# A change to a kernel

A Trainium2 kernel in raw Bass. Each change is traced through the code before it is run; then its result is given, and at the end why.

## The inputs

From the reference program:

~~~python
D_MODEL = 2048
BATCH = 1
SEQ = 256
DEPTH = 1
DEC_BATCH = 8
DEC_SEQ = 4
PAST_LEN = 1024
PAGE_SIZE = 128
ATTN_WIDTH = D_MODEL // 2
SSM_WIDTH = D_MODEL - ATTN_WIDTH
HEAD_DIM = 64
N_HEADS = ATTN_WIDTH // HEAD_DIM
N_KV_HEADS = 4
Q_PER_KV = N_HEADS // N_KV_HEADS
KV_WIDTH = N_KV_HEADS * HEAD_DIM
WINDOW = 128
BLOCK = 128
SSM_GROUP = 16
N_SSM_GROUPS = SSM_WIDTH // SSM_GROUP
STATE_DIM = 64
D_FF = 4 * D_MODEL
PROJ_WIDTH = ATTN_WIDTH + 2 * KV_WIDTH + SSM_WIDTH
EPS = 1e-6
NEG_INF = -1e30
DT_MIN = 1e-3
DT_MAX = 1e-1
kernel_name = 'hymba_swa_sink_s5_step'
_drawn_inputs = setup_inputs
def setup_inputs(seed: int = 0) -> dict:
    key = jax.random.key(seed)
    ks = jax.random.split(key, 32)
    f32 = jnp.float32
    nrm = lambda k, shape, s: jax.random.normal(k, shape, f32) * s
    gain = lambda k, shape: 1.0 + 0.05 * jax.random.normal(k, shape, f32)
    L = DEPTH
    G, P, H = N_SSM_GROUPS, STATE_DIM, SSM_GROUP
    a_im_base = math.pi * jnp.arange(P, dtype=f32)
    return {
        'x_prompt': nrm(ks[0], (BATCH, SEQ, D_MODEL), 1.0),
        'x_sample': nrm(ks[1], (DEC_BATCH, DEC_SEQ, D_MODEL), 1.0),
        'cache_k': nrm(ks[2], (L, DEC_BATCH, WINDOW, N_KV_HEADS, HEAD_DIM), 1.0),
        'cache_v': nrm(ks[3], (L, DEC_BATCH, WINDOW, N_KV_HEADS, HEAD_DIM), 1.0),
        'state_ssm_re': nrm(ks[4], (L, DEC_BATCH, G, P), 0.3),
        'state_ssm_im': nrm(ks[5], (L, DEC_BATCH, G, P), 0.3),
        'attn_norm_g': gain(ks[6], (L, D_MODEL)),
        'w_in': nrm(ks[7], (L, D_MODEL, PROJ_WIDTH), D_MODEL ** -0.5),
        'q_norm_g': gain(ks[8], (L, HEAD_DIM)),
        'k_norm_g': gain(ks[9], (L, HEAD_DIM)),
        'attn_sinks': nrm(ks[10], (L, N_HEADS), 1.0),
        'ssm_A_re': -0.5 + 0.01 * jax.random.normal(ks[11], (L, G, P), f32),
        'ssm_A_im': a_im_base + 0.01 * jax.random.normal(ks[12], (L, G, P), f32),
        'ssm_log_dt': jax.random.uniform(ks[13], (L, G), f32, math.log(DT_MIN), math.log(DT_MAX)),
        'ssm_B_re': nrm(ks[14], (L, G, P, H), (2 * H) ** -0.5),
        'ssm_B_im': nrm(ks[15], (L, G, P, H), (2 * H) ** -0.5),
        'ssm_C_re': nrm(ks[16], (L, G, H, P), (2 * P) ** -0.5),
        'ssm_C_im': nrm(ks[17], (L, G, H, P), (2 * P) ** -0.5),
        'ssm_D': nrm(ks[18], (L, SSM_WIDTH), 1.0),
        'w_glu': nrm(ks[19], (L, SSM_WIDTH, SSM_WIDTH), SSM_WIDTH ** -0.5),
        'b_glu': nrm(ks[20], (L, SSM_WIDTH), 0.01),
        'attn_out_g': gain(ks[21], (L, ATTN_WIDTH)),
        'ssm_out_g': gain(ks[22], (L, SSM_WIDTH)),
        'w_out': nrm(ks[23], (L, D_MODEL, D_MODEL), D_MODEL ** -0.5),
        'mlp_norm_g': gain(ks[24], (L, D_MODEL)),
        'w_mlp_up': nrm(ks[25], (L, D_MODEL, D_FF), D_MODEL ** -0.5),
        'w_mlp_down': nrm(ks[26], (L, D_FF, D_MODEL), D_FF ** -0.5),
    }
def setup_inputs(seed=0):
    import zlib
    import numpy as np
    out = dict(_drawn_inputs(seed))
    spreads = {}
    factors = {'q_norm_g': 2.949, 'ssm_A_re': 18.937, 'b_glu': 24.761}
    for name, (base, spread) in spreads.items():
        noise = np.random.default_rng([zlib.crc32(name.encode()), seed]).standard_normal(out[name].shape)
        drawn = base * np.exp(spread * noise) if base else spread * noise
        out[name] = __import__('jax').numpy.asarray(drawn.astype(out[name].dtype))
    for name, factor in factors.items():
        out[name] = (out[name] * factor).astype(out[name].dtype)
    return out
~~~

## The kernel

This version passes the check below. Parts that the changes do not touch are left out, as marked.

~~~python
from contextlib import ExitStack
import concourse.bass as bass
import numpy as np
from concourse import mybir
F32 = mybir.dt.float32
F32R = mybir.dt.float32r
ALU = mybir.AluOpType
ACT = mybir.ActivationFunctionType
AX = mybir.AxisListType
D_MODEL, SEQ, DEC_BATCH, DEC_SEQ = 2048, 256, 8, 4
ATTN_WIDTH = SSM_WIDTH = D_MODEL // 2
HEAD_DIM, N_KV_HEADS, Q_PER_KV, WINDOW = 64, 4, 4, 128
# ... lines 13 to 15 left out
N_GROUPS = SSM_WIDTH // SSM_GROUP
D_FF = 4 * D_MODEL
EPS = 1e-6
P = 128
SAMPLE = DEC_BATCH * DEC_SEQ
TOK = SEQ + SAMPLE
KT = D_MODEL // P
QT = ATTN_WIDTH // P
PAIRS = N_GROUPS // 2
CHUNK = 32
NCHUNK = TOK // CHUNK
LAST_CHUNK = SEQ // CHUNK - 1
HALF_PAIRS = PAIRS // 2
# ... lines 29 to 67 left out
    return sum(FULLS.get(name, 1) for name, _ in UNITS[:unit + 1] if name not in STEPS_AT_END and name != "none")
def evacuations(unit):
    return sum(n for _, n in UNITS[unit % 2:unit + 1:2]) + len(
        range(N_UNITS + (unit - N_UNITS) % 2, unit + 1, 2))
SMALL = {}
def _small_columns():
    at = 0
    for name, width in (("g_in", KT), ("g_mlp", KT), ("g_attn", QT), ("g_ssm", QT), ("d_skip", QT),
                        ("b_glu", QT), ("g_q", 1), ("g_k", 1), ("sink_rows", 2),
                        ("sinks", N_HEADS), ("a_re", PAIRS), ("a_im", PAIRS), ("log_dt", PAIRS), ("eps", 1),
                        ("h0", 2 * PAIRS * DEC_BATCH)):
        SMALL[name] = slice(at, at + width)
# ... lines 80 to 82 left out
CONST = {"ones": slice(0, 128), "ident": slice(128, 256), "head_mean": slice(256, 384),
         "delta": slice(384, 768)}
# ... lines 85 to 87 left out
def build_program(nc, ins, outs):
    ctx = ExitStack()
    with ctx:
        place = [16512]
        def sb(name, cols, dt=F32, at=None):
            if at is None:
                at = place[0]
                place[0] += -(-4 * cols // 32) * 32
                assert place[0] <= 229344, place[0]
            return nc.alloc_sbuf_tensor_at(name, [P, cols], dt, offset=at), at
        def sem(name):
            return ctx.enter_context(nc.semaphore(name))
        T4 = OUTS * TOK
        HALF_COLS = HALF_PAIRS * CHUNK
        PAIR_COLS = PAIRS * CHUNK
        w_raw, _ = sb("w_raw", SLOTS * STEP_COLS)
        w_hi, at_wh = sb("w_hi", SLOTS * STEP_COLS, F32R)
        w_lo, at_wl = sb("w_lo", SLOTS * STEP_COLS, F32R)
        h_t, _ = sb("h_t", KT * TOK)
        mov_a, at_a = sb("mov_a", KT * 2 * TOK, F32R)
        mov_b, at_b = sb("mov_b", KT * 2 * TOK, F32R)
        u_t, at_u = sb("u_t", QT * TOK)
# ... lines 110 to 116 stand in the diff
        turn_1, _ = sb("turn_1", 2 * 2 * TOK)
        small, _ = sb("small", N_SMALL)
        const, _ = sb("const", N_CONST)
        r_b, _ = sb("r_b", TOK)
        r_s, _ = sb("r_s", TOK)
        ssq, _ = sb("ssq", TOK)
        ssq_s, _ = sb("ssq_s", TOK)
        stat, _ = sb("stat", 81)
        last_0, _ = sb("last_0", 2 * HALF_PAIRS * 9)
        last_1, _ = sb("last_1", 2 * HALF_PAIRS * 9)
        tables, _ = sb("tables", 4 * PAIR_COLS, at=at_wh)
        turn_0, _ = sb("turn_0", 2 * 2 * TOK, at=at_wl)
        decay, _ = sb("decay", PAIR_COLS, at=at_wl + 4608)
        decay_s, _ = sb("decay_s", PAIR_COLS, at=at_wl + 4608 + 4096)
        carry_e, _ = sb("carry_e", 4 * PAIRS, at=at_wl + 4608 + 8192)
        carry_p, _ = sb("carry_p", 4 * HALF_PAIRS, at=at_wl + 4608 + 8192 + 512)
        disc, _ = sb("disc", 14 * PAIRS, at=at_wl + 4608 + 8192 + 768)
        x_g, _ = sb("x_g", KT * TOK, at=at_a)
        at_a2 = at_a + 4 * KT * TOK
        x_sq, _ = sb("x_sq", KT * TOK, at=at_a2)
# ... lines 137 to 143 stand in the diff
        pt_samp, _ = sb("pt_samp", 512, at=at_a + 8192 + 2560)
        pt_new, _ = sb("pt_new", 512, at=at_a + 8192 + 2560 + 2048)
        sample_bias, _ = sb("sample_bias", 4 * SAMPLE_KEYS, at=at_a + 8192 + 2560 + 2048 + 2048)
        s_head, _ = sb("s_head", 2 * 4 * 384, at=at_a2)
        q_blk, _ = sb("q_blk", 2 * DEC_BATCH * 32, at=at_a2 + 12288)
        pt_head, _ = sb("pt_head", 2 * 4 * 384, at=at_b + 4 * KT * TOK)
        gate, _ = sb("gate", QT * TOK, at=at_bw)
        sq_a1, _ = sb("sq_a1", T4, at=at_bw + 4 * QT * TOK)
        t_b, _ = sb("t_b", 2 * T4, at=at_q)
        s_relu, _ = sb("s_relu", 2 * T4, at=at_u)
        psum = ctx.enter_context(nc.psum_tensor("psum", [P, 8, 512], F32))
# ... lines 155 to 161 left out
        a4 = mov_a[:, :].rearrange("p (k h t) -> p k h t", h=2, t=TOK)
        b4 = mov_b[:, :].rearrange("p (k h t) -> p k h t", h=2, t=TOK)
        xg3 = x_g[:, :].rearrange("p (k t) -> p k t", t=TOK)
        xsq3 = x_sq[:, :].rearrange("p (k t) -> p k t", t=TOK)
        u3 = u_t[:, :].rearrange("p (k t) -> p k t", t=TOK)
        q3 = q_t[:, :].rearrange("p (k t) -> p k t", t=TOK)
# ... lines 168 to 174 stand in the diff
        vc3 = v_cache[:, :].rearrange("p (n c) -> p n c", n=DEC_BATCH)
        kc4 = k_cache[:, :].rearrange("p (g n s) -> p g n s", g=2, s=WINDOW)
        ss3 = s_samp[:, :].rearrange("p (b s) -> p b s", b=4)
        pts = pt_samp[:, :].rearrange("p (g n h c) -> p g n h c", g=2, n=DEC_BATCH, h=2)
        ptn = pt_new[:, :].rearrange("p (g n h c) -> p g n h c", g=2, n=DEC_BATCH, h=2)
        sh4 = s_head[:, :].rearrange("p (u b s) -> p u b s", u=2, b=4)
# ... lines 181 to 185 left out
        qb4 = q_blk[:, :].rearrange("p (g n c) -> p g n c", g=2, n=DEC_BATCH)
        last4 = [t[:, :].rearrange("p (r j n) -> p r j n", r=2, n=9) for t in (last_0, last_1)]
        disc3 = disc[:, :].rearrange("p (k j) -> p k j", j=PAIRS)
# ... lines 189 to 193 left out
        st5 = states[:, :].rearrange("p (c r j s) -> p c r j s", c=NCHUNK, r=2, s=CHUNK)
        turn4 = [t[:, :].rearrange("p (c r n) -> p c r n", c=NCHUNK, r=2) for t in (turn_0, turn_1)]
        ot5 = out_turn[:, :].rearrange("p (u r c n) -> p u r c n", u=2, r=2, c=NCHUNK)
        ot6 = out_turn[:, :].rearrange("p (u r c j s) -> p u r c j s", u=2, r=2, c=NCHUNK, s=CHUNK)
        tab4 = tables[:, :].rearrange("p (k j s) -> p k j s", k=4, s=CHUNK)
# ... lines 199 to 201 left out
        dec3 = decay[:, :].rearrange("p (j s) -> p j s", s=CHUNK)
        decs3 = decay_s[:, :].rearrange("p (j s) -> p j s", s=CHUNK)
        decs4 = decay_s[:, :].rearrange("p (j n i) -> p j n i", n=DEC_BATCH, i=DEC_SEQ)
        DT, AR, TH, TC, K0, K1, MAG, SIN, COS, ABR, ABI, CR, CI, TMP = range(14)
        T_COS, T_SIN, T_RE, T_IM = range(4)
# ... lines 207 to 209 left out
        def over_tiles(ap, n):
            return ap.unsqueeze(1).to_broadcast([P, n, TOK])
        def banks(unit, n=OUTS, cols=TOK):
            b = 4 * (unit % 2)
            return psum[:, b:b + n, 0:cols]
# ... lines 215 to 221 left out
        h0_loaded = sem("h0_loaded")
        ones_loaded = sem("ones_loaded")
        const_loaded = sem("const_loaded")
        b_loaded = sem("b_loaded")
# ... lines 226 to 245 left out
        h0_turned = sem("h0_turned")
# ... lines 247 to 300 left out
        def _(sp):
            def load_step(n):
                if n >= S_SPLIT + SLOTS:
                    sp.wait_ge(lo_split[n % SLOTS], (n - S_SPLIT) // SLOTS)
                elif n >= SLOTS:
                    sp.wait_ge(step_used, n - SLOTS + 1)
                sp.dma_start(raw3[:, n % SLOTS, :], ins["w"][n, :, :]).then_inc(raw_loaded[n % SLOTS], 16)
            first = SMALL["h0"].start
            sp.dma_start(small[:, 0:first], ins["small"][:, 0:first]).then_inc(small_loaded, 16)
            sp.dma_start(raw4[:, 0, 0, :], ins["w"][0, :, 0:STEP_N]).then_inc(w_first, 16)
            sp.dma_start(raw4[:, 0, 1, :], ins["w"][0, :, STEP_N:STEP_COLS]).then_inc(raw_loaded[0], 16)
            load_step(1)
            sp.dma_start(h_t[:, 2 * TOK:T4], ins["x"][:, 2 * TOK:T4]).then_inc(x_loaded[0], 16)
            for k in range(1, 4):
                if k > 1:
                    load_step(k)
                sp.dma_start(h_t[:, k * T4:(k + 1) * T4], ins["x"][:, k * T4:(k + 1) * T4]) \
                    .then_inc(x_loaded[k], 16)
            sp.dma_start(const[:, CONST["ones"]], ins["const"][:, CONST["ones"]]).then_inc(ones_loaded, 16)
            load_step(4)
            sp.dma_start(small[:, first:N_SMALL], ins["small"][:, first:N_SMALL]).then_inc(h0_loaded, 16)
            load_step(5)
            sp.dma_start(b_w[:, :], ins["b"][:, :]).then_inc(b_loaded, 16)
            for n in range(6, S_U1 + 2):
                load_step(n)
            rest = slice(CONST["ident"].start, N_CONST)
            sp.dma_start(const[:, rest], ins["const"][:, rest]).then_inc(const_loaded, 16)
            sp.dma_start(c_w[:, :], ins["c"][:, :]).then_inc(c_loaded, 16)
            for n in range(S_U1 + 2, S_U1 + 6):
                load_step(n)
            sp.dma_start(outs["kc"][:, :, :, :],
                         ins["kc"].rearrange("p (g n s) -> p g n s", g=2, s=WINDOW)[:, :, :, DEC_SEQ:WINDOW]) \
# ... lines 333 to 335 left out
            sp.dma_start(outs["vc"][:, :, :], ins["vc"][:, DEC_SEQ:WINDOW, :]).then_inc(stored, 16)
            sp.wait_ge(last_copied, 4)
            sp.dma_start(outs["last"][0, :, :], last_0[:, :]).then_inc(stored, 16)
            for n in range(S_Q0 + 6, S_GLU + 2):
                load_step(n)
            sp.wait_ge(k_ready, 1)
            sp.dma_start(outs["kv"][:, :], kv_t[:, :]).then_inc(stored, 16)
            for n in range(S_GLU + 2, S_GLU + SLOTS):
                load_step(n)
            unit_full(sp, UNIT["g_q1"])
            sp.dma_start(k_cache[:, :], ins["kc"][:, :]).then_inc(kc_loaded, 16)
            sp.dma_start(sample_bias[:, :], ins["sample_bias"][:, :]).then_inc(bias_loaded, 16)
            for n in range(S_SPLIT, S_SPLIT + 2):
                load_step(n)
            unit_full(sp, UNIT["ssc"])
            sp.dma_start(vc3, ins["vc"].rearrange("n s c -> s n c")).then_inc(vc_loaded, 16)
            sp.wait_ge(last_copied, 8)
            sp.dma_start(outs["last"][1, :, :], last_1[:, :]).then_inc(stored, 16)
# ... lines 354 to 357 left out
            with sp.Fori(0, (N_STEPS - S_MLP) // SLOTS) as i:
                for s in range(SLOTS):
                    sp.wait_ge(lo_split[s], i + (S_MLP - S_SPLIT) // SLOTS)
                    sp.dma_start(raw3[:, s, :],
                                 ins["w"][bass.ds(i * SLOTS + (S_MLP + s), 1), :, :].rearrange("o p n -> p (o n)")) \
                        .then_inc(raw_loaded[s], 16)
            for g in range(3):
                sp.wait_ge(added, 4 * (N_BLOCKS - 1) + g + 1)
                sp.dma_start(outs["y"][:, g * T4:(g + 1) * T4], h_t[:, g * T4:(g + 1) * T4]) \
                    .then_inc(stored, 16)
            for o in range(OUTS):
                sp.wait_ge(last_ready, o + 1)
                tile = slice((12 + o) * TOK, (13 + o) * TOK)
                sp.dma_start(outs["y"][:, tile], h_t[:, tile]).then_inc(stored, 16)
            sp.wait_ge(stored, 16 * (5 + 3 + OUTS))
        @block.scalar
        def _(act):
# ... lines 375 to 394 left out
            act.dma_start(h_t[:, 0:TOK], ins["x"][:, 0:TOK]).then_inc(x_first, 16)
            act.dma_start(h_t[:, TOK:2 * TOK], ins["x"][:, TOK:2 * TOK]).then_inc(x_second, 16)
            act.wait_ge(small_loaded, 16)
            nc.scalar.activation(disc3[:, DT, :], small[:, SMALL["log_dt"]], ACT.Exp).then_inc(disc_fun, 1)
# ... lines 399 to 401 left out
            nc.scalar.activation(disc3[:, MAG, :], disc3[:, AR, :], ACT.Exp).then_inc(disc_fun, 1)
            nc.scalar.activation(disc[:, SIN * PAIRS:(COS + 1) * PAIRS],
                                 disc[:, TH * PAIRS:(TC + 1) * PAIRS], ACT.Sin).then_inc(disc_fun, 1)
# ... lines 405 to 409 left out
            rho = disc3[:, MAG, :]
            nc.scalar.activation(dec3[:, :, 1:CHUNK], rho.unsqueeze(2).to_broadcast([P, PAIRS, CHUNK - 1]), ACT.Copy) \
                .then_inc(decay_filled, 1)
            for i in range(1, DEC_SEQ):
                nc.scalar.activation(decs4[:, :, :, i], rho.unsqueeze(2).to_broadcast([P, PAIRS, DEC_BATCH]),
# ... lines 415 to 418 left out
            def move_u(half, q):
                src, dst = u3[:, 4 * half + q, :], au3[:, q, :]
                nc.scalar.activation(dst[64:128, :], src[0:64, :], ACT.Copy)
                nc.scalar.activation(dst[0:64, :], src[64:128, :], ACT.Copy).then_inc(u_moved, 1)
# ... lines 423 to 438 left out
            nc.scalar.activation(v_tok[:, 0:512], psum[:, b0 + 2, 0:512], ACT.Copy).then_inc(evacuated[u % 2], 1)
# ... lines 440 to 490 left out
            def sample_pt_out():
# ... lines 492 to 494 left out
                nc.scalar.activation(pt_samp[:, :], psum[:, b0, 0:512], ACT.Copy).then_inc(evacuated[u % 2], 1)
                nc.scalar.activation(pt_new[0:SAMPLE, :], psum[0:SAMPLE, b0 + 1, 0:512], ACT.Copy) \
                    .then_inc(evacuated[u % 2], 1)
            def gate_out(m):
# ... lines 499 to 501 left out
                for o in range(4):
                    done = nc.scalar.activation(gate3[:, 4 * m + o, :], banks(u)[:, o, :], ACT.Tanh,
                                                bias=gain_column("b_glu", 4 * m + o), scale=0.5)
                done.then_inc(evacuated[u % 2], 1)
# ... lines 506 to 600 left out
        def _(dve):
            own = [0]
            def link(ins_):
                own[0] += 1
                ins_.then_inc(dve_done, 1)
            def linked():
                dve.wait_ge(dve_done, own[0])
# ... lines 608 to 615 left out
            def tt(out, x, y, op):
                return nc.vector.tensor_tensor(out, x, y, op)
# ... lines 618 to 634 left out
            link(nc.vector.scalar_tensor_tensor(both, turns, pi_hi - two_pi, both, ALU.mult, ALU.add))
            linked()
            nc.vector.tensor_scalar(both, both, 3.1415925, -3.1415925, ALU.min, ALU.max).then_inc(disc_arg, 1)
            inv, tmp = disc3[:, K0, :], disc3[:, K1, :]
# ... lines 639 to 641 left out
            link(tt(inv, inv, tmp, ALU.add))
# ... lines 643 to 645 left out
            sin_cos = disc3[:, SIN:COS + 1, :]
            link(tt(disc3[:, TH:TC + 1, :], sin_cos, sin_cos, ALU.mult))
            linked()
            link(tt(disc3[:, TH, :], disc3[:, TH, :], disc3[:, TC, :], ALU.add))
            linked()
            link(nc.vector.tensor_scalar(disc3[:, TH, :], disc3[:, TH, :], -0.5, 1.5, ALU.mult, ALU.add))
            linked()
            link(tt(sin_cos, sin_cos, disc3[:, TH, :].unsqueeze(1).to_broadcast([P, 2, PAIRS]), ALU.mult))
            linked()
            abr, abi, cr, ci, am1 = (disc3[:, k, :] for k in (ABR, ABI, CR, CI, TMP))
            link(nc.vector.tensor_copy(tab4[:, T_COS, :, 0], disc3[:, COS, :]))
            link(nc.vector.tensor_copy(tab4[:, T_SIN, :, 0], disc3[:, SIN, :]))
            link(tt(abr, disc3[:, MAG, :], disc3[:, COS, :], ALU.mult))
            link(tt(abi, disc3[:, MAG, :], disc3[:, SIN, :], ALU.mult))
            linked()
            n = 1
            while n < CHUNK:
                old = tab4[:, T_COS:T_SIN + 1, :, 0:n]
                parts = [prod[:, k * 1024:k * 1024 + 64 * n].rearrange("p (r j s) -> p r j s", r=2, s=n)
                         for k in range(2)]
                for k in range(2):
                    base = tab4[:, T_COS + k, :, n - 1].unsqueeze(1).unsqueeze(3).to_broadcast([P, 2, PAIRS, n])
                    link(tt(parts[k], old, base, ALU.mult))
                linked()
                link(tt(tab4[:, T_COS, :, n:2 * n], parts[0][:, 0, :, :], parts[1][:, 1, :, :], ALU.subtract))
                grown = tt(tab4[:, T_SIN, :, n:2 * n], parts[0][:, 1, :, :], parts[1][:, 0, :, :], ALU.add)
                if 2 * n == CHUNK:
# ... lines 673 to 678 left out
            def fold(tiles, total, first, signal):
                link(tt(tiles[:, 0:2, :], tiles[:, 0:2, :], tiles[:, 2:4, :], ALU.add))
                linked()
                if first:
                    tt(total[:, :], tiles[:, 0, :], tiles[:, 1, :], ALU.add).then_inc(signal, 1)
                    return
                link(tt(tiles[:, 0, :], tiles[:, 0, :], tiles[:, 1, :], ALU.add))
                linked()
                tt(total[:, :], total[:, :], tiles[:, 0, :], ALU.add).then_inc(signal, 1)
# ... lines 688 to 692 left out
            link(nc.vector.tensor_scalar(am1, abr, -1.0, None, ALU.add))
# ... lines 694 to 697 left out
            link(tt(cr, cr, tmp, ALU.add))
# ... lines 699 to 702 left out
            link(tt(ci, ci, tmp, ALU.subtract))
# ... lines 704 to 707 left out
            parts = [prod[:, k * 2048:(k + 1) * 2048].rearrange("p (r j s) -> p r j s", r=2, s=CHUNK)
                     for k in range(2)]
            for k, coef in ((0, cr), (1, ci)):
                link(tt(parts[k], tab4[:, T_COS:T_SIN + 1, :, :],
                        coef.unsqueeze(1).unsqueeze(3).to_broadcast([P, 2, PAIRS, CHUNK]), ALU.mult))
            linked()
            link(tt(tab4[:, T_RE, :, :], parts[0][:, 0, :, :], parts[1][:, 1, :, :], ALU.add))
            link(tt(tab4[:, T_IM, :, :], parts[1][:, 0, :, :], parts[0][:, 1, :, :], ALU.subtract))
            rho = disc3[:, MAG, :]
            link(tt(ce4[:, 0, 0, :], rho, tab4[:, T_COS, :, CHUNK - 1], ALU.mult))
            link(tt(ce4[:, 0, 1, :], rho, tab4[:, T_COS, :, CHUNK - 1], ALU.mult))
            link(tt(ce4[:, 1, 0, :], rho, tab4[:, T_SIN, :, CHUNK - 1], ALU.mult))
# ... lines 720 to 724 left out
                unit_read(dve, unit)
                roots[0] += 1
                nc.vector.reciprocal(buf[:, :], buf[:, :]).then_inc(r_ready, 1)
                dve.wait_ge(r_ready, roots[0])
            def project_out(name, dst):
# ... lines 730 to 736 stand in the diff
                tt(u3[:, o, :], banks(u)[:, o, :], r_b[:, :], ALU.mult).then_inc(evacuated[u % 2], 1)
            def turn_in(half, n):
                u, j = UNIT[f"bu{half}"], HALF_PAIRS * half + n
                m, jj = n // 2, n % 2
                b = 4 * (u % 2) + 2 * jj
                arrived = psum[:, b:b + 2, 0:TOK].rearrange("p r (c s) -> p r c s", s=CHUNK)
                if jj == 0 and m >= 2:
                    dve.wait_ge(turn_added, 7 * half + m - 1)
                part_full(dve, u, n)
                re, im = (tab4[:, k, j, :].unsqueeze(1).unsqueeze(1).to_broadcast([P, 2, NCHUNK, CHUNK])
                          for k in (T_RE, T_IM))
                tt(st5[:, :, :, n, :].rearrange("p c r s -> p r c s"), arrived, re, ALU.mult)
                crossed = turn4[m % 2][:, :, ::-1, CHUNK * jj:CHUNK * jj + CHUNK]
                tt(crossed.rearrange("p c r s -> p r c s"), arrived, im, ALU.mult).then_inc(evacuated[u % 2], 1)
            def add_last(half):
                part_read(dve, UNIT[f"bu{half}"], HALF_PAIRS - 1)
                cols = slice(HALF_COLS - 2 * CHUNK, HALF_COLS)
# ... lines 754 to 774 stand in the diff
                for r in range(2):
                    link(nc.vector.tensor_tensor_scan(st4[:, c, r, :], rate[:, cols], st4[:, c, r, :], 0.0,
                                                      ALU.mult, ALU.add))
            def carry(half, c):
                js = slice(HALF_PAIRS * half, HALF_PAIRS * half + HALF_PAIRS)
                end = st5[:, c - 1, :, :, CHUNK - 1]
                linked()
                link(tt(cp4, ce4[:, :, :, js], end.unsqueeze(1).to_broadcast([P, 2, 2, HALF_PAIRS]), ALU.mult))
                linked()
                start = st5[:, c, :, :, 0]
                link(tt(start, start, cp4[:, 0, :, :], ALU.add))
                linked()
                link(tt(start, start, cp4[:, 1, ::-1, :], ALU.add))
                linked()
            def scan_samples(half):
                js = slice(HALF_PAIRS * half, HALF_PAIRS * half + HALF_PAIRS)
                start = st5[:, NCHUNK - 1, :, :, 0:CHUNK:DEC_SEQ]
                link(tt(start, start, h0v[:, :, js, :], ALU.add))
# ... lines 793 to 799 left out
            def turn_out(half, o):
                k = 4 * half + o
                cols = slice(P * o, P * o + P)
# ... lines 803 to 808 left out
                sin = tab3[:, T_SIN, at:at + P].unsqueeze(1).to_broadcast([P, NCHUNK, P])
                cos = tab3[:, T_COS, at:at + P].unsqueeze(1).unsqueeze(1).to_broadcast([P, NCHUNK, 2, P])
# ... lines 811 to 815 left out
            def y_out(half):
                u = UNIT[f"y{half}"]
                for o in range(4):
                    q = 4 * half + o
                    part_full(dve, u, o)
                    nc.vector.scalar_tensor_tensor(u3[:, q, :], u3[:, q, :], gain_column("d_skip", q),
                                                   banks(u)[:, o, :], ALU.mult, ALU.add) \
                        .then_inc(evacuated[u % 2], 1)
            def q_norm(m, buf):
# ... lines 825 to 834 stand in the diff
            dve.wait_ge(decay_zeroed, 2)
            dve.wait_ge(h0_turned, 1)
            dve.wait_ge(turn_added, 7)
            linked()
            scan_samples(0)
            scan(0, range(4))
# ... lines 841 to 849 left out
            for n in range(HALF_PAIRS):
                turn_in(1, n)
# ... lines 852 to 869 left out
            def soft_max(i):
# ... lines 871 to 874 left out
                for b in range(4):
                    t, half = 2 * i + b // 2, b % 2
                    head = (2 * (t // 4) + half) * Q_PER_KV + t % 4
                    biased = nc.vector.scalar_tensor_tensor(sh4[:, s, b, :], delta, SLOPES[head],
                                                            banks(u, 4, 384)[:, b, :], ALU.mult, ALU.add)
# ... lines 880 to 886 left out
                sink = small[:, sinks:sinks + 4].unsqueeze(1).to_broadcast([P, 2, 4])
# ... lines 888 to 891 left out
                tt(stat[:, at + 24:at + 32].rearrange("p (k b) -> p k b", k=2), sink,
                   stat[:, at + 8:at + 16].rearrange("p (k b) -> p k b", k=2), ALU.add).then_inc(max_ready, 1)
            def soft_scale(i, n_softmax):
# ... lines 895 to 897 left out
                link(tt(total, total, stat[:, at + 24:at + 32], ALU.add))
# ... lines 899 to 901 left out
                for blk, cols in ((0, slice(0, 128)), (1, slice(128, 384))):
                    inverse = stat[:, at + 16 + 4 * blk:at + 20 + 4 * blk].unsqueeze(2) \
                        .to_broadcast([P, 4, cols.stop - cols.start])
                    scaled = tt(sh4[:, s, :, cols], sh4[:, s, :, cols], inverse, ALU.mult)
                scaled.then_inc(probs_ready, 1)
            def sample_max():
# ... lines 908 to 911 left out
                tt(ss3, banks(u, 4, SAMPLE_KEYS), bias, ALU.add).then_inc(evacuated[u % 2], 1)
# ... lines 913 to 915 left out
                sink = small[:, SMALL["sink_rows"]].unsqueeze(2).to_broadcast([P, 2, 2])
# ... lines 917 to 921 left out
                tt(stat[:, 76:80].rearrange("p (g b) -> p g b", g=2), sink,
                   stat[:, 68:72].rearrange("p (g b) -> p g b", g=2), ALU.add).then_inc(max_ready, 1)
            def sample_scale(n_softmax):
                dve.wait_ge(exp_ready, n_softmax)
                link(tt(stat[:, 72:76], stat[:, 72:76], stat[:, 76:80], ALU.add))
# ... lines 927 to 941 left out
            for half in range(2):
                rows = slice(64 * half, 64 * half + 64)
                for g in range(2):
                    src = q3[rows, 4 * g:4 * g + 4, SEQ:TOK].rearrange("p r (n i) -> p n r i", i=DEC_SEQ)
# ... lines 946 to 961 left out
            def samples_out():
                u = UNIT["spv"]
                unit_full(dve, u)
                for g in range(2):
                    dst = q3[:, 4 * g:4 * g + 4, SEQ:TOK].rearrange("p r (n i) -> p r n i", i=DEC_SEQ)
                    src = psum[:, 4 * (u % 2) + g, 0:P].rearrange("p (n r i) -> p r n i", r=Q_PER_KV, i=DEC_SEQ)
# ... lines 968 to 1096 left out
            for o in range(OUTS):
# ... lines 1098 to 1100 left out
                tt(h3[:, 12 + o, :], h3[:, 12 + o, :], tb4[:, 1, o, :], ALU.add).then_inc(last_ready, 1)
        @block.gpsimd
        def _(pool):
            def tt(out, x, y, op):
                return nc.gpsimd.tensor_tensor(out, x, y, op)
# ... lines 1106 to 1108 left out
            def add_turned(half):
                for m in range(HALF_PAIRS // 2 - 1):
# ... lines 1111 to 1114 left out
                    tt(im, im, turn4[m % 2][:, :, 1, :], ALU.add).then_inc(turn_added, 1)
            def copy_last(half):
                for o in range(4):
                    k = 4 * half + o
                    js = slice(4 * o, 4 * o + 4)
                    pool.wait_ge(turned_out, k + 1)
                    tt(last4[half][:, :, js, 0], st5[:, LAST_CHUNK, :, js, CHUNK - 1],
                       ot6[:, k % 2, :, LAST_CHUNK, :, CHUNK - 1], ALU.add)
                    tt(last4[half][:, :, js, 1:9], st5[:, NCHUNK - 1, :, js, DEC_SEQ - 1:CHUNK:DEC_SEQ],
                       ot6[:, k % 2, :, NCHUNK - 1, :, DEC_SEQ - 1:CHUNK:DEC_SEQ], ALU.add) \
# ... lines 1125 to 1131 left out
            def add_group(g, unit, buf, past=0):
                unit_read(pool, unit, past)
                tt(h3[:, 4 * g:4 * g + 4, :], h3[:, 4 * g:4 * g + 4, :], tb4[:, buf, :, :], ALU.add) \
                    .then_inc(added, 1)
            def relu_lo(g, past=0, split_before=0):
                pool.wait_ge(hid_hi, past * 4 + (split_before + g + 1))
                tt(b4[:, 4 * g:4 * g + 4, 1, :], sr4[:, g % 2, :, :], b4[:, 4 * g:4 * g + 4, 0, :].bitcast(F32),
                   ALU.subtract).then_inc(hid_lo, 1)
# ... lines 1140 to 1149 left out
        def _(pe):
            def mm(out, lhs_t, rhs, start=True, stop=True):
                return nc.tensor.matmul(out, lhs_t, rhs, start=start, stop=stop)
            def gemm(unit, first_step, n_steps, mov, past=0, past_units=0, ready=None, part=None):
# ... lines 1154 to 1156 left out
                for k in part:
# ... lines 1158 to 1162 left out
                    for o in range(OUTS):
# ... lines 1164 to 1167 left out
                        mm(out, w_h, x_h, start=k == 0, stop=False)
                        mm(out, w_h, x_l, start=False, stop=False)
                        last_mm = mm(out, w_l, x_h, start=False, stop=k == n_steps * STEP_K - 1)
                    if kk == STEP_K - 1:
                        last_mm.then_inc(step_used, 1)
            def gemm_full(name, first_step, n_steps, mov, ready=None, part=None):
# ... lines 1174 to 1177 left out
                for k in part:
# ... lines 1179 to 1185 left out
                    for o in range(OUTS):
                        last_mm = mm(banks(unit)[:, o, :], raw4[:, n % SLOTS, kk, o * P:(o + 1) * P], mov[:, k, :],
# ... lines 1188 to 1195 left out
            def sum_over_features(unit, total, signal, count):
                unit_free(pe, unit)
                pe.wait_ge(signal, count)
                mm(banks(unit, 1)[:, 0, :], ones, total[:, :]).then_inc(psum_full, 1)
            def project_pair(half, n):
                u, j = UNIT[f"bu{half}"], HALF_PAIRS * half + n
# ... lines 1202 to 1204 left out
                    if moved:
                        pe.wait_ge(u_moved, j // 4)
                if n == 0:
                    unit_free(pe, u)
                elif n >= 2:
# ... lines 1210 to 1218 stand in the diff
                if o == 0:
                    unit_free(pe, u)
                    pe.wait_ge(c_ready, 1)
                pe.wait_ge(turned_out, k + 1)
                for i, (r, turned) in enumerate(((0, False), (0, True), (1, False), (1, True))):
                    for jj in range(4):
                        j = HALF_PAIRS * half + 4 * o + jj
                        out = psum[32 * jj:32 * jj + 32, 4 * (u % 2) + o, 0:TOK] \
                            .rearrange("p (c s) -> p c s", s=CHUNK)
                        src = ot6[:, k % 2, r, :, jj, :] if turned else st5[:, :, r, 4 * o + jj, :]
                        done = mm(out, c4[:, r, j, :], src, start=i == 0, stop=i == 3)
                done.then_inc(psum_full, 1)
            def head_means(name, squares, n):
                u = UNIT[name]
                unit_free(pe, u)
                for k in range(n):
                    done = mm(banks(u)[:, k, :], head_mean, squares[:, k, :])
                return done
            def scores(i):
                u = UNIT[f"sc{i}"]
                unit_free(pe, u)
                for b0 in (0, 2):
                    for first, last, keys in ((0, 128, 128), (128, 256, 256)):
                        for b in (b0, b0 + 1):
                            t, rows = 2 * i + b // 2, slice(64 * (b % 2), 64 * (b % 2) + 64)
                            out = banks(u, 4, 384)[:, b, first:first + keys]
                            done = mm(out, q3[rows, t, first:last], kv3[rows, t // 4, 0:keys])
                done.then_inc(psum_full, 1)
            def turn_probs(i, n_softmax):
# ... lines 1248 to 1250 left out
                for b in range(4):
                    for k in range(3):
                        cols = slice(128 * k, 128 * k + 128)
                        done = nc.tensor.transpose(banks(u, 4, 384)[:, b, cols], sh4[:, i % 2, b, cols], ident)
                done.then_inc(psum_full, 1)
            def attend(g):
# ... lines 1257 to 1260 left out
                for r in range(4):
                    for part, (block, start, stop) in enumerate(((0, True, True), (0, True, False), (1, False, True))):
                        for half in range(2):
                            rows = slice(64 * half, 64 * half + 64)
                            cols = slice(64 * (2 * g + half), 64 * (2 * g + half) + 64)
                            probs = pt4[:, r // 2, 2 * (r % 2) + half, P * part:P * part + P]
                            at = P * min(part, 1)
                            done = mm(psum[rows, 4 * (u % 2) + r, at:at + P], v3[:, block, cols], probs, start, stop)
                done.then_inc(psum_full, 1)
# ... lines 1270 to 1273 left out
                    gemm(UNIT["glu1"], S_SPLIT, HALF_STEPS, b4, ready=tiles_ready(u_lo, per=4), part=tiles)
            pe.wait_ge(warm_filled, 1)
            zeros = mov_b[:, 8192:8704]
            for cols in 4 * [512] + 6 * [TOK]:
                mm(banks(UNIT["rms_x"], 1, 512)[:, 0, 0:cols], zeros[:, 0:P], zeros[:, 0:cols])
            gemm_full("g_u0", S_U0, GROUP_STEPS, xg3, tiles_ready(x_gained), range(12))
            pe.wait_ge(ones_loaded, 16)
            sum_over_features(UNIT["rms_x"], ssq, x_summed, 4)
            gemm_full("g_u0", S_U0, GROUP_STEPS, xg3, tiles_ready(x_gained), range(12, KT))
            pe.wait_ge(b_loaded, 16)
            for m in range(HALF_PAIRS // 2):
                project_pair(0, 2 * m)
                project_pair(0, 2 * m + 1)
                gemm_full("g_u1", S_U1, GROUP_STEPS, xg3, part=range(m, m + 1))
            gemm_full("g_u1", S_U1, GROUP_STEPS, xg3, part=range(8, KT))
            gemm_full("g_kv", S_KV, GROUP_STEPS, xg3, part=range(12))
            project_states(0, 0)
            gemm_full("g_kv", S_KV, GROUP_STEPS, xg3, part=range(12, 14))
            project_states(0, 1)
# ... lines 1293 to 1296 left out
            for m in range(HALF_PAIRS // 2):
# ... lines 1298 to 1305 left out
            for g in range(2):
                for t in range(2):
                    nc.tensor.transpose(psum[:, b0 + 2, t * KV_WIDTH + g * P:t * KV_WIDTH + (g + 1) * P],
                                        kv3[:, 2 + g, t * P:(t + 1) * P], ident)
                turned = nc.tensor.transpose(psum[0:SAMPLE, b0 + 3, g * P:(g + 1) * P],
# ... lines 1311 to 1334 left out
            for g in range(2):
                for n in range(DEC_BATCH):
                    out = psum[32 * (n % 4):32 * (n % 4) + 32, 4 * (u % 2) + 2 * g + n // 4, :]
                    mm(out[:, 0:WINDOW], qb4[:, g, n, :], kc4[:, g, n, :])
                    done = mm(out[:, WINDOW:WINDOW + SAMPLE], qb4[:, g, n, :], kv3[:, g, SEQ:TOK])
            done.then_inc(psum_full, 1)
# ... lines 1341 to 1353 left out
            for b in range(4):
                nc.tensor.transpose(psum[:, 4 * (u % 2), b * P:(b + 1) * P], ss3[:, b, 0:WINDOW], ident)
                turned = nc.tensor.transpose(psum[0:SAMPLE, 4 * (u % 2) + 1, b * P:(b + 1) * P],
# ... lines 1357 to 1360 left out
            b4_of = {"s": b4[:, 0:QT, :, :], "a": b4[:, QT:KT, :, :]}
            def mix(name, g, tiles):
                first = QT * "sa".index(name)
# ... lines 1364 to 1372 left out
            for g in range(2):
                parts = [(slice(64 * (2 * g + half), 64 * (2 * g + half) + 64),
                          psum[64 * half:64 * half + 64, 4 * (u % 2) + g, 0:P]) for half in range(2)]
                for half, (cols, out) in enumerate(parts):
                    mm(out, v3[0:SAMPLE, 2, cols], ptn[0:SAMPLE, g, :, half, :], stop=False)
                for n in range(DEC_BATCH):
                    for half, (cols, out) in enumerate(parts):
                        done = mm(out[:, 16 * n:16 * n + 16], vc3[:, n, cols], pts[:, g, n, half, :],
                                  start=False, stop=n == DEC_BATCH - 1)
            done.then_inc(psum_full, 1)
# ... lines 1383 to 1401 left out
            def last_group(unit, first_step, mov, past):
# ... lines 1403 to 1405 left out
                for o in range(OUTS):
                    out = banks(unit)[:, o, :]
                    for k in range(KT - 4, KT):
# ... lines 1409 to 1411 left out
                        mm(out, w_h, mov[:, k, 0, :], start=False, stop=False)
                        mm(out, w_h, mov[:, k, 1, :], start=False, stop=False)
                        done = mm(out, w_l, mov[:, k, 0, :], start=False, stop=k == KT - 1)
                    done.then_inc(last_full, 1)
# ... lines 1416 to 1429 left out
_OUTS = {
    "y": (P, KT * TOK),
    "kv": (P, OUTS * TOK),
    "kc": (P, 2, DEC_BATCH, WINDOW - DEC_SEQ),
    "vc": (DEC_BATCH, WINDOW - DEC_SEQ, KV_WIDTH),
    "last": (2, P, 2 * 16 * 9),
}
def _tiles(a, tiles):
    return a.reshape((tiles, P) + a.shape[1:]).swapaxes(0, 1)
def _lay_out(x):
    f = np.float32
    heads = [(2 * g + half) * Q_PER_KV + r for g in range(2) for r in range(Q_PER_KV) for half in range(2)]
    head_order = np.concatenate([np.arange(h * HEAD_DIM, (h + 1) * HEAD_DIM) for h in heads])
    o_k, o_u = ATTN_WIDTH, ATTN_WIDTH + 2 * KV_WIDTH
    def steps(w):
        return w.reshape(-1, STEP_K, P, STEP_N).transpose(0, 2, 1, 3).reshape(-1, P, STEP_COLS)
    w_in, w_out, w_glu = x["w_in"][0], x["w_out"][0], x["w_glu"][0]
    up, down = x["w_mlp_up"][0], x["w_mlp_down"][0]
    w = np.empty((N_STEPS, P, STEP_COLS), f)
    q_cols = w_in[:, :ATTN_WIDTH][:, head_order]
    for at, cols in ((S_U0, w_in[:, o_u:o_u + 512]), (S_U1, w_in[:, o_u + 512:]), (S_KV, w_in[:, o_k:o_u]),
                     (S_Q0, q_cols[:, :512]), (S_Q1, q_cols[:, 512:])):
        w[at:at + GROUP_STEPS] = steps(cols)
    mix = np.concatenate([w_out[ATTN_WIDTH:], w_out[:ATTN_WIDTH][head_order]])
    for g in range(4):
        cols = slice(g * STEP_N, (g + 1) * STEP_N)
        at = S_WO + GROUP_STEPS * g
# ... lines 1457 to 1466 left out
    tokens = np.concatenate([x["x_prompt"][0], x["x_sample"].reshape(SAMPLE, D_MODEL)])
    small = np.zeros((P, N_SMALL), f)
# ... lines 1469 to 1472 left out
    put("g_attn", _tiles(x["attn_out_g"][0][head_order], QT))
    put("g_ssm", _tiles(x["ssm_out_g"][0], QT))
    put("d_skip", _tiles(x["ssm_D"][0], QT))
    put("b_glu", _tiles(x["b_glu"][0], QT))
    put("g_q", np.concatenate([x["q_norm_g"][0]] * 2)[:, None])
    put("g_k", np.concatenate([x["k_norm_g"][0]] * 2)[:, None])
    sinks = x["attn_sinks"][0]
    put("sinks", np.broadcast_to(sinks[heads], (P, N_HEADS)))
    by_row = sinks.reshape(2, 2, Q_PER_KV)
    put("sink_rows", np.broadcast_to(by_row[None, :, :, :, None], (4, 2, 2, Q_PER_KV, DEC_SEQ))
        .transpose(0, 2, 3, 4, 1).reshape(P, 2))
    put("a_re", x["ssm_A_re"][0].reshape(PAIRS, P).T)
    put("a_im", x["ssm_A_im"][0].reshape(PAIRS, P).T)
    put("log_dt", np.repeat(x["ssm_log_dt"][0].reshape(PAIRS, 2), STATE_DIM, axis=1).T)
    put("eps", EPS)
    h0 = np.stack([x["state_ssm_re"][0], x["state_ssm_im"][0]])
    put("h0", h0.reshape(2, DEC_BATCH, PAIRS, P).transpose(3, 0, 2, 1).reshape(P, -1))
    def by_state(b):
        out = np.zeros((2, STATE_DIM, PAIRS, 2, SSM_GROUP), f)
        b = b.reshape(PAIRS, 2, STATE_DIM, SSM_GROUP)
        for k in range(2):
            out[k, :, :, k, :] = b[:, k].transpose(1, 0, 2)
        return out.reshape(P, PAIRS * 32)
    def by_channel(b, moved):
        out = np.zeros((4, 2, SSM_GROUP, QT, 2, STATE_DIM), f)
        b = b.reshape(QT, 4, 2, STATE_DIM, SSM_GROUP)
# ... lines 1499 to 1505 stand in the diff
    kc = x["cache_k"][0].reshape(DEC_BATCH, WINDOW, 2, P).transpose(3, 2, 0, 1).reshape(P, -1)
    vc = x["cache_v"][0].reshape(DEC_BATCH, WINDOW, KV_WIDTH)
    laid = {"w": w, "x": tokens.T.reshape(KT, P, TOK).transpose(1, 0, 2).reshape(P, -1), "small": small,
            "b": b_in, "c": c_in, "kc": kc, "vc": vc, "const": _constants(),
            "sample_bias": _sample_bias()}
    return {k: np.ascontiguousarray(v) for k, v in laid.items()}
def _constants():
    const = np.zeros((P, N_CONST), np.float32)
    const[:, CONST["ident"]] = np.eye(P)
    const[:, CONST["ones"]] = 1.0
    const[:, CONST["head_mean"]] = np.kron(np.eye(2), np.ones((HEAD_DIM, HEAD_DIM))) / HEAD_DIM
    i, j = np.arange(P)[:, None], np.arange(P)[None, :]
    own = np.where(j <= i, -(i - j), MASKED)
    before = np.where(j >= i, -(i + P - j), MASKED)
    const[:, CONST["delta"]] = np.concatenate([own, before, own], axis=1)
    return const
def _sample_bias():
    bias = np.full((4, 2, Q_PER_KV, DEC_SEQ, 2, 2, SAMPLE_KEYS), MASKED)
    for n4, half, r, i, g, nb in np.ndindex(4, 2, Q_PER_KV, DEC_SEQ, 2, 2):
# ... lines 1525 to 1528 left out
        for j in range(i + 1):
            row[WINDOW + (4 * nb + n4) * DEC_SEQ + j] = -slope * (i - j)
    return bias.reshape(P, 4 * SAMPLE_KEYS).astype(np.float32)
def kernel(**inputs):
    import concourse.bacc as bacc
    from concourse.bass_utils import run_bass_kernel_spmd
    arrays = _lay_out({k: np.asarray(v) for k, v in inputs.items()})
    nc = bacc.Bacc("TRN2", target_bir_lowering=False, num_devices=1)
    ins = {k: nc.dram_tensor(f"in_{k}", a.shape, F32, kind="ExternalInput").ap() for k, a in arrays.items()}
    outs = {k: nc.dram_tensor(f"out_{k}", shape, F32, kind="ExternalOutput").ap() for k, shape in _OUTS.items()}
    build_program(nc, ins, outs)
    res = run_bass_kernel_spmd(nc, [{f"in_{k}": a for k, a in arrays.items()}], core_ids=[0]).results[0]
    y, kv, kc, vc, last = (res[f"out_{k}"] for k in _OUTS)
    y = y.reshape(P, KT, TOK).transpose(2, 1, 0).reshape(TOK, D_MODEL)
    kv = kv.reshape(P, 2, 2, TOK).transpose(3, 1, 2, 0).reshape(TOK, 2, N_KV_HEADS, HEAD_DIM)
    new_prompt = [kv[SEQ - WINDOW:SEQ, c][None, None] for c in range(2)]
    kept_k = kc.transpose(2, 3, 1, 0).reshape(DEC_BATCH, WINDOW - DEC_SEQ, N_KV_HEADS, HEAD_DIM)
    kept_v = vc.reshape(DEC_BATCH, WINDOW - DEC_SEQ, N_KV_HEADS, HEAD_DIM)
    new_sample = [np.concatenate([kept, kv[SEQ:, c].reshape(DEC_BATCH, DEC_SEQ, N_KV_HEADS, HEAD_DIM)], axis=1)[None]
                  for c, kept in enumerate((kept_k, kept_v))]
    states = last.reshape(2, 2, STATE_DIM, 2, PAIRS // 2, 9).transpose(3, 5, 0, 4, 1, 2) \
        .reshape(2, 9, N_GROUPS, STATE_DIM)
    out = (y[:SEQ][None], y[SEQ:].reshape(DEC_BATCH, DEC_SEQ, D_MODEL), new_prompt[0], new_prompt[1],
           states[0, :1][None], states[1, :1][None], new_sample[0], new_sample[1],
           states[0, 1:][None], states[1, 1:][None])
    return tuple(np.ascontiguousarray(a) for a in out)
~~~

## The check

Each version is built for the chip and then run in the instruction-level simulator with its race detector on. The run must end, and the outputs must be finite and agree with the reference within bounds. A version can fail by a data race, a semaphore race, a deadlock, NaN or inf, wrong values, a read of memory that it has not written, or a refusal by the build. The simulator fills memory that was never written with NaN and refuses most reads of bytes that still belong to an earlier tile.

## Change 1, to the kernel above

~~~diff
--- before.py
+++ after.py
@@ -110,7 +110,7 @@
         q_t, at_q = sb("q_t", QT * TOK)
         kv_t, _ = sb("kv_t", T4)
         v_tok, _ = sb("v_tok", 3 * KV_WIDTH)
-        b_w, at_bw = sb("b_w", 2 * QT * P)
+        h0_prod, at_bw = sb("h0_prod", 2 * QT * P)
         c_w, _ = sb("c_w", 2 * PAIRS * 32)
         sq, _ = sb("sq", T4)
         au, _ = sb("au", T4)
@@ -137,7 +137,7 @@
         out_turn, _ = sb("out_turn", 2 * 2 * NCHUNK * P, at=at_a2)
         states, _ = sb("states", 2 * HALF_PAIRS * TOK, at=at_b)
         prod, _ = sb("prod", 4 * PAIR_COLS, at=at_b)
-        h0_prod, _ = sb("h0_prod", 4 * PAIRS * 7, at=at_q)
+        b_w, _ = sb("b_w", 4 * QT * P, at=at_q)
         k_cache, _ = sb("k_cache", 2 * DEC_BATCH * WINDOW, at=at_a)
         v_cache, _ = sb("v_cache", DEC_BATCH * KV_WIDTH, at=at_a)
         s_samp, _ = sb("s_samp", 4 * 160, at=at_a + 8192)
@@ -168,7 +168,7 @@
         kv3 = kv_t[:, :].rearrange("p (k t) -> p k t", t=TOK)
         v3 = v_tok[:, :].rearrange("p (k c) -> p k c", c=KV_WIDTH)
         c4 = c_w[:, :].rearrange("p (r j c) -> p r j c", r=2, c=32)
-        bw4 = b_w[:, :].rearrange("p (r q m) -> p r q m", r=2, m=P)
+        bw5 = b_w[:, :].rearrange("p (r q s m) -> p r q s m", r=2, s=2, m=P)
         sq3 = sq[:, :].rearrange("p (k t) -> p k t", t=TOK)
         au3 = au[:, :].rearrange("p (k t) -> p k t", t=TOK)
         h0v = small[:, SMALL["h0"]].rearrange("p (r j n) -> p r j n", r=2, n=DEC_BATCH)
@@ -730,7 +730,23 @@
                 u = UNIT[name]
                 unit_full(dve, u)
                 tt(dst, banks(u), over_tiles(r_b[:, :], OUTS), ALU.mult).then_inc(evacuated[u % 2], 1)
+            def turn_h0():
+                dve.wait_ge(h0_loaded, 16)
+                parts = [h0_prod[:, k * 448:(k + 1) * 448].rearrange("p (r j n) -> p r j n", r=2, n=7)
+                         for k in range(2)]
+                later = h0v[:, :, :, 1:DEC_BATCH]
+                for k in range(2):
+                    angle = tab4[:, T_COS + k, :, DEC_SEQ - 1:CHUNK - 1:DEC_SEQ].unsqueeze(1) \
+                        .to_broadcast([P, 2, PAIRS, DEC_BATCH - 1])
+                    link(tt(parts[k], later, angle, ALU.mult))
+                linked()
+                link(tt(later[:, 0, :, :], parts[0][:, 0, :, :], parts[1][:, 1, :, :], ALU.add))
+                link(tt(later[:, 1, :, :], parts[0][:, 1, :, :], parts[1][:, 0, :, :], ALU.subtract))
+                linked()
+                rho = disc3[:, MAG, :].unsqueeze(1).unsqueeze(3).to_broadcast([P, 2, PAIRS, DEC_BATCH])
+                tt(h0v, h0v, rho, ALU.mult).then_inc(h0_turned, 1)
             one_over_root(UNIT["rms_x"], r_b)
+            turn_h0()
             u = UNIT["g_u0"]
             unit_full(dve, u)
             for o in range(4):
@@ -754,21 +770,6 @@
                 re, im = st4[:, :, 0, cols], st4[:, :, 1, cols]
                 link(tt(re, re, turn4[1][:, :, 0, :], ALU.subtract))
                 link(tt(im, im, turn4[1][:, :, 1, :], ALU.add))
-            def turn_h0():
-                dve.wait_ge(h0_loaded, 16)
-                parts = [h0_prod[:, k * 448:(k + 1) * 448].rearrange("p (r j n) -> p r j n", r=2, n=7)
-                         for k in range(2)]
-                later = h0v[:, :, :, 1:DEC_BATCH]
-                for k in range(2):
-                    angle = tab4[:, T_COS + k, :, DEC_SEQ - 1:CHUNK - 1:DEC_SEQ].unsqueeze(1) \
-                        .to_broadcast([P, 2, PAIRS, DEC_BATCH - 1])
-                    link(tt(parts[k], later, angle, ALU.mult))
-                linked()
-                link(tt(later[:, 0, :, :], parts[0][:, 0, :, :], parts[1][:, 1, :, :], ALU.add))
-                link(tt(later[:, 1, :, :], parts[0][:, 1, :, :], parts[1][:, 0, :, :], ALU.subtract))
-                linked()
-                rho = disc3[:, MAG, :].unsqueeze(1).unsqueeze(3).to_broadcast([P, 2, PAIRS, DEC_BATCH])
-                tt(h0v, h0v, rho, ALU.mult).then_inc(h0_turned, 1)
             def scan_chunk(half, c):
                 cols = slice(HALF_COLS * half, HALF_COLS * half + HALF_COLS)
                 rate = decay_s if c == NCHUNK - 1 else decay
@@ -825,10 +826,7 @@
                 dve.wait_ge(rsqrt_ready, 2 + m)
                 nc.vector.scalar_tensor_tensor(q3[:, 4 * m:4 * m + 4, :], q3[:, 4 * m:4 * m + 4, :],
                                                stat[:, 80:81], buf, ALU.mult, ALU.mult).then_inc(q_ready, 1)
-            for n in range(2):
-                turn_in(0, n)
-            turn_h0()
-            for n in range(2, HALF_PAIRS):
+            for n in range(HALF_PAIRS):
                 turn_in(0, n)
             add_last(0)
             dve.wait_ge(decay_filled, DEC_SEQ)
@@ -1210,9 +1208,9 @@
                     part_read(pe, u, n - 2)
                 for r in range(2):
                     at = 32 * ((j + 2) % 4) if moved and r else 32 * (j % 4)
-                    rows = slice(at, at + 32)
+                    rows = slice(at // 64 * 64, at // 64 * 64 + 64)
                     src = au3[rows, n // 4, :] if moved and r else u3[rows, j // 4, :]
-                    done = mm(psum[:, 4 * (u % 2) + 2 * (n % 2) + r, 0:TOK], bw4[rows, r, j // 4, :], src)
+                    done = mm(psum[:, 4 * (u % 2) + 2 * (n % 2) + r, 0:TOK], bw5[rows, r, j // 4, at // 32 % 2, :], src)
                 done.then_inc(psum_full, 1)
             def project_states(half, o):
                 u, k = UNIT[f"y{half}"], 4 * half + o
@@ -1499,7 +1497,11 @@
         for k in range(2):
             out[:, k, :, :, k, :] = b[:, :, k].transpose(1, 3, 0, 2)
         out[:, :, :, moved] = np.roll(out[:, :, :, moved], 2, axis=0)
-        return out.reshape(P, QT * P)
+        rows = out.reshape(4, 32, QT, P)
+        alone = np.zeros((4, 32, QT, 2, P), f)
+        for k in range(4):
+            alone[k, :, :, k % 2, :] = rows[k]
+        return alone.reshape(P, 2 * QT * P)
     b_in = np.concatenate([by_channel(x["ssm_B_re"][0], slice(0, 0)),
                            by_channel(x["ssm_B_im"][0], slice(1, QT))], axis=1)
     c_in = np.concatenate([by_state(x[n][0].transpose(0, 2, 1)) for n in ("ssm_C_re", "ssm_C_im")], axis=1)
~~~

### Trace

1. The diff, hunk by hunk.
 - Allocation: the standalone slot at `at_bw` (2·QT·P = 2048 columns) now belongs to `h0_prod`; `gate` still sits on it.
 - Aliases: `b_w` becomes 4·QT·P columns at `at_q`; `h0_prod` leaves `at_q`.
 - View: `bw4` becomes `bw5`, with `s=2` inserted.
 - DVE: `turn_h0` is defined earlier and called after `one_over_root(UNIT["rms_x"], r_b)`; it uses `h0_loaded`, `h0_turned`, `tab4`, `disc3`.
 - DVE: the old definition goes.
 - DVE: the call between turn_in(0, 1) and turn_in(0, 2) goes, leaving one loop.
 - PE: `project_pair` reads 64 rows and a slab `at // 32 % 2`.
 - Host: `by_channel` returns P × 2·QT·P.

2. Host layout against the matmul. `out` has shape (4,2,16,8,2,64), and it reshapes to (4,32,8,128). Block k is placed at slab k % 2 and the other slab is zero. For j=0, at=0, rows 0:64, slab 0: rows 0:32 hold B and rows 32:64 hold zeros. For j=1, at=32, rows 0:64, slab 1: rows 0:32 are zero and 32:64 hold B. For j=3, at=96, rows 64:128, slab 1. The product equals the old K=32 one provided the extra 32 rows of the moving operand are finite. Rows of `u3` are whole tiles, and `move_u` writes `dst[64:128, :]` and `dst[0:64, :]`, so all of `au3` for that tile is written.

3. Moved pairs. at = 32·((j+2)%4), and the host rolls by 2 along the block axis before `alone` is filled. Slab parity follows the rolled block, and adding 2 keeps parity. Start partitions are 0 or 64 on both operands, K=64 with M=128. These are lawful start partitions by the Trainium skill's TensorE page (0/32/64/96, matching operands).

4. DMA shape. Each `by_channel` gives 2·8·128 = 2048 columns, the pair gives 4096, and `b_w` has 4·8·128 = 4096. `sp.dma_start(b_w[:, :], ins["b"][:, :])` agrees. In `bw5` r has stride 2048, q 256, s 128; the concatenation puts re first. This agrees too.

5. `h0_prod` in its new slot: parts use columns 0:448 and 448:896, inside 2048. `gate` overlays it much later (GLU), after `h0_turned`. The former tenant `b_w` no longer loads there. No early reader of these bytes under another name appears in print.

6. Does the earlier `turn_h0` stall anything for ever? It waits `h0_loaded` ≥ 16. SP issues that load after load_step(4), and before any step that could need DVE's g_u0 evacuation. PE's `g_u0` waits on gained x and the ones, both upstream of this point in DVE. So DVE resumes. Its angles come from `tab4` T_COS/T_SIN, grown earlier on DVE; T_RE/T_IM are separate rows. Within it, `linked()` separates products, sums and the rho multiply. Its last instruction increments `h0_turned`, and `dve.wait_ge(h0_turned, 1)` still stands before `scan_samples(0)`.

7. Now the bytes under the enlarged `b_w`. q_t has 8·288 = 2304 columns. Allocation follows in order: q_t, kv_t, v_tok. With OUTS = 4 (the "kv" output is reshaped as P, 2, 2, TOK), kv_t has 1152 columns and v_tok 768. Relative to `at_q`: q_t 0:2304, kv_t 2304:3456, v_tok 3456:4224. `b_w` spans 0:4096, so it covers all kv_t and 640 columns of v_tok. No padding intervenes, each size being a multiple of 32 bytes.

8. Which B values lie under kv_t? r=1 starts at 2048, tile q at 2048+256q. Tile 4 is 3072:3328 and tile 5 is 3328:3584. kv_t tiles 2 and 3, which are V (`kv3[:, 2 + g, ...]` is turned into v_tok), are 2880:3168 and 3168:3456. So V lies on all of B_im tile 4 and slab 0 of tile 5. Half 1 of `project_pair` reads exactly j//4 = 4..7 with r = 1.

9. Is V written before those reads? PE runs `g_kv` k = 0..13 around project_states(0, 0) and (0, 1), before the second `for m in range(HALF_PAIRS // 2)` loop. `project_out` writes `tt(dst, banks(u), over_tiles(r_b[:, :], OUTS), ALU.mult)` and takes the group out of PSUM. The call that names g_kv is left out, as are the PE loop's lines.

10. Can the missing lines place it after half 1? PSUM has two groups of four banks, `b = 4 * (unit % 2)`. g_kv takes one and y0, interleaved with it, the other. bu1 needs one group, and `unit_free(pe, u)` at n == 0 demands the evacuation of the same-parity predecessor. If bu1 follows g_kv, V must be out before pair (1, 0). If bu1 follows y0, g_kv keeps its group until the next unit of its parity, probably g_q0, interleaved in the half-1 loop as g_u1 is in the half-0 one. DVE evacuates in queue order, so with that interleaving g_kv must be emptied before the `turn_in(1, n)` loop. The likeliest destination is kv_t itself, which `outs["kv"]` stores.

11. Effect: for pairs 16..19 the imaginary part multiplies V projections where B_im and its zero rows should be, and pairs 20 and 22 of tile 5 (slab 0) are hit too. The values are finite. States of half 1, `last`, y and the mix all move by order one.

12. Race or value? If bu1 follows g_kv, `unit_free` orders the DVE write before the PE reads, a clean ordering with wrong contents. In the other arrangement the order goes through y0's evacuation, which follows on the DVE queue if kv is emptied first; otherwise the first pairs could race. Half-0 reads precede g_kv's completion on PE, where matmuls complete in program order, so the overwrite is ordered after them.

13. Other tenants: v_tok is written by ACT from transposes that PE issues after the half-1 loop, and its evacuation needs their completion. q_t from g_q0 can be written only once that GEMM is full. Neither precedes the half-1 reads if g_q0 ends after the pairs.

14. Weighing: the padding trick, shapes and moved `turn_h0` hold. The fault is that `b_w` must live until the last half-1 pair while kv_t, under its r=1 tiles, is filled before. It would surface as finite wrong SSM states; a reported race is the second possibility, depending on unseen lines.

Verdict before the run: it gives wrong values (chance of passing: 10 in 100).

### Result

The version read memory that it had not written, or went out of bounds.

~~~text
RuntimeError: Attempt to read data for sbuf tensor b_w_85 (id: 42) accessed memory that's potentially conflicting with
  - kv_t_57 (line 97, 
~~~

## Why change 1 failed

Another version passed the same check. Against the failing version:

~~~diff
--- before.py
+++ after.py
@@ -110,7 +110,7 @@
         q_t, at_q = sb("q_t", QT * TOK)
         kv_t, _ = sb("kv_t", T4)
         v_tok, _ = sb("v_tok", 3 * KV_WIDTH)
-        h0_prod, at_bw = sb("h0_prod", 2 * QT * P)
+        b_w, at_bw = sb("b_w", 2 * QT * P)
         c_w, _ = sb("c_w", 2 * PAIRS * 32)
         sq, _ = sb("sq", T4)
         au, _ = sb("au", T4)
@@ -137,7 +137,8 @@
         out_turn, _ = sb("out_turn", 2 * 2 * NCHUNK * P, at=at_a2)
         states, _ = sb("states", 2 * HALF_PAIRS * TOK, at=at_b)
         prod, _ = sb("prod", 4 * PAIR_COLS, at=at_b)
-        b_w, _ = sb("b_w", 4 * QT * P, at=at_q)
+        h0_prod, _ = sb("h0_prod", 4 * PAIRS * 7, at=at_a2)
+        b_im, _ = sb("b_im", 2 * QT * P, at=at_q)
         k_cache, _ = sb("k_cache", 2 * DEC_BATCH * WINDOW, at=at_a)
         v_cache, _ = sb("v_cache", DEC_BATCH * KV_WIDTH, at=at_a)
         s_samp, _ = sb("s_samp", 4 * 160, at=at_a + 8192)
@@ -168,7 +169,7 @@
         kv3 = kv_t[:, :].rearrange("p (k t) -> p k t", t=TOK)
         v3 = v_tok[:, :].rearrange("p (k c) -> p k c", c=KV_WIDTH)
         c4 = c_w[:, :].rearrange("p (r j c) -> p r j c", r=2, c=32)
-        bw5 = b_w[:, :].rearrange("p (r q s m) -> p r q s m", r=2, s=2, m=P)
+        bw4 = [t[:, :].rearrange("p (q s m) -> p q s m", s=2, m=P) for t in (b_w, b_im)]
         sq3 = sq[:, :].rearrange("p (k t) -> p k t", t=TOK)
         au3 = au[:, :].rearrange("p (k t) -> p k t", t=TOK)
         h0v = small[:, SMALL["h0"]].rearrange("p (r j n) -> p r j n", r=2, n=DEC_BATCH)
@@ -320,7 +321,8 @@
             load_step(4)
             sp.dma_start(small[:, first:N_SMALL], ins["small"][:, first:N_SMALL]).then_inc(h0_loaded, 16)
             load_step(5)
-            sp.dma_start(b_w[:, :], ins["b"][:, :]).then_inc(b_loaded, 16)
+            sp.dma_start(b_w[:, :], ins["b"][:, 0:2 * QT * P]).then_inc(b_loaded, 16)
+            sp.dma_start(b_im[:, :], ins["b"][:, 2 * QT * P:4 * QT * P]).then_inc(b_loaded, 16)
             for n in range(6, S_U1 + 2):
                 load_step(n)
             rest = slice(CONST["ident"].start, N_CONST)
@@ -1210,7 +1212,7 @@
                     at = 32 * ((j + 2) % 4) if moved and r else 32 * (j % 4)
                     rows = slice(at // 64 * 64, at // 64 * 64 + 64)
                     src = au3[rows, n // 4, :] if moved and r else u3[rows, j // 4, :]
-                    done = mm(psum[:, 4 * (u % 2) + 2 * (n % 2) + r, 0:TOK], bw5[rows, r, j // 4, at // 32 % 2, :], src)
+                    done = mm(psum[:, 4 * (u % 2) + 2 * (n % 2) + r, 0:TOK], bw4[r][rows, j // 4, at // 32 % 2, :], src)
                 done.then_inc(psum_full, 1)
             def project_states(half, o):
                 u, k = UNIT[f"y{half}"], 4 * half + o
@@ -1278,7 +1280,7 @@
             pe.wait_ge(ones_loaded, 16)
             sum_over_features(UNIT["rms_x"], ssq, x_summed, 4)
             gemm_full("g_u0", S_U0, GROUP_STEPS, xg3, tiles_ready(x_gained), range(12, KT))
-            pe.wait_ge(b_loaded, 16)
+            pe.wait_ge(b_loaded, 32)
             for m in range(HALF_PAIRS // 2):
                 project_pair(0, 2 * m)
                 project_pair(0, 2 * m + 1)
~~~

The message names the pair: a read of `b_w` met bytes belonging to `kv_t`. In columns from `at_q`, `q_t` takes 0:2304, `kv_t` 2304:3456 and `v_tok` 3456:4224. The line `b_w, _ = sb("b_w", 4 * QT * P, at=at_q)` covers 0:4096. In `bw5`, the r=1 tile for q starts at 2048 + 256q, so tile 4 is 3072:3328 and lies under the V tiles of `kv_t` (2880:3456). The load fills these bytes early, then the `g_kv` evacuation writes `kv_t`, and then a `project_pair` matmul reads `b_w`. The first such read is likely pair 16, slab 0, columns 3072:3200. The instruction is not named, and the evacuating call is not printed.

The deciding rule comes from the check's own text and the message: most reads under this name of bytes that hold another tensor's data are refused.

The repair returns `b_w` (2048 columns) to its own slot, and puts `b_im` (2048) inside the 2304 columns of `q_t`. The split view, the two loads, `bw4[r]` and `pe.wait_ge(b_loaded, 32)` follow from that, and `h0_prod` moves to `at_a2`. This removes the overlap with `kv_t` and `v_tok`; `b_im` still shares bytes with `q_t`.

A chip would be harmed as well: V projections would serve as B_im weights, giving finite wrong states (not run). Before the change, the real and imaginary B both sat in the `at_bw` slot, whose other printed tenant is `gate`, not `kv_t`.

The trace in hindsight. Steps 7 and 8 reach the cause, and their sums recount correctly: 4096 − 3456 = 640 columns of `v_tok`, tile 4 at 3072:3328, tile 5 slab 0 at 3328:3456. The wrong turn is step 12, "Race or value?", repeated in step 14. Only those two outcomes were weighed. It was assumed that an ordered overwrite followed by a read would run on to a comparison of outputs. The check states that the simulator "refuses most reads of bytes that still belong to an earlier tile". `b_w` and `kv_t` are separate allocations made through `alloc_sbuf_tensor_at`, and the matmul reads the bytes as `b_w` after they have been written as `kv_t`. Step 11's finite values describe what a chip would likely compute, whereas the simulator stops at the read itself. The possible race in step 12 was not reported. The passing version no longer lays any B operand over `kv_t`, so that suspicion has no ground there.

To carry over. When a raw Bass buffer grows over an aliased address, add up which neighbours it now covers and compare its last read with their first write. If that read comes after the write under another tensor's name and covers bytes it wrote, this check refuses it in most cases, before any wrong value is compared.
